# Scratch placement for the half-partition fold of the norm's square sums, in the scalar and vector engines' residual code

A Trainium2 kernel in raw Bass, reviewed for correctness before it was run.

## The reference

~~~python
import jax, jax.numpy as jnp
from jax import lax
import numpy as np
D_MODEL = 1024
BATCH = 1
SEQ = 512
DEPTH = 2
N_MIXERS = 2
N_HGRN_LAYERS = (DEPTH + 1) // 2
N_ATTN_LAYERS = DEPTH // 2
HGRN_EXPAND = 128
HGRN_HEADS = D_MODEL // HGRN_EXPAND
HGRN_KEY_DIM = HGRN_EXPAND
HGRN_VAL_DIM = D_MODEL // HGRN_HEADS
HGRN_QK_WIDTH = HGRN_HEADS * HGRN_KEY_DIM
HGRN_V_WIDTH = HGRN_HEADS * HGRN_VAL_DIM
HGRN_IN_WIDTH = 2 * HGRN_QK_WIDTH + 2 * HGRN_V_WIDTH
HGRN_CHUNK = 64
ATTN_HEAD_DIM = 128
DILATED_GROUPS = ((128, 1), (512, 4), (2048, 16))
HEADS_PER_GROUP = 4
N_GROUPS = len(DILATED_GROUPS)
ATTN_HEADS = HEADS_PER_GROUP * N_GROUPS
ATTN_WIDTH = ATTN_HEADS * ATTN_HEAD_DIM
ROPE_THETA = 10000.0
D_FF = ((8 * D_MODEL // 3 + 255) // 256) * 256
NORM_EPS = 1e-6
def rmsnorm(x, gain):
    xf = x.astype(jnp.float32)
    y = xf * lax.rsqrt(jnp.mean(xf * xf, axis=-1, keepdims=True) + NORM_EPS)
    return (y * gain.astype(jnp.float32)).astype(x.dtype)
def rope_tables(seq_len):
    inv_freq = 1.0 / (ROPE_THETA ** (jnp.arange(0, ATTN_HEAD_DIM, 2, dtype=jnp.float32) / ATTN_HEAD_DIM))
    pos = jnp.arange(seq_len, dtype=jnp.float32)
    ang = pos[:, None] * inv_freq[None, :]
    return jnp.cos(ang)[:, None, :], jnp.sin(ang)[:, None, :]
def apply_rope(x, cos, sin):
    xf = x.astype(jnp.float32)
    x1, x2 = jnp.split(xf, 2, axis=-1)
    out = jnp.concatenate([x1 * cos - x2 * sin, x2 * cos + x1 * sin], axis=-1)
    return out.astype(x.dtype)
def hgrn2_mixer(u, w_in, lower_bound, out_gain, w_out):
    B, S, _ = u.shape
    H, K, V, C = HGRN_HEADS, HGRN_KEY_DIM, HGRN_VAL_DIM, HGRN_CHUNK
    proj = u @ w_in
    q, f, i, g = jnp.split(proj, [HGRN_QK_WIDTH, 2 * HGRN_QK_WIDTH, 2 * HGRN_QK_WIDTH + HGRN_V_WIDTH], axis=-1)
    lb = lower_bound.astype(jnp.float32)
    forget = lb + (1.0 - lb) * jax.nn.sigmoid(f.astype(jnp.float32))
    key = 1.0 - forget
    log_f = jnp.log(forget)
    query = jax.nn.silu(q.astype(jnp.float32))
    value = i.astype(jnp.float32)
    def to_chunks(t, d):
        return t.reshape(B, S // C, C, H, d).transpose(1, 0, 3, 2, 4)
    xs = (to_chunks(query, K), to_chunks(key, K), to_chunks(value, V), to_chunks(log_f, K))
    causal = jnp.tril(jnp.ones((C, C), dtype=bool))[:, :, None]
    def chunk_step(state, inp):
        qc, kc, vc, gc = inp
        b = jnp.cumsum(gc, axis=2)
        o_inter = jnp.einsum('bhck,bhkv->bhcv', qc * jnp.exp(b), state)
        diff = b[:, :, :, None, :] - b[:, :, None, :, :]
        decay = jnp.exp(jnp.where(causal, diff, -jnp.inf))
        scores = jnp.einsum('bhtk,bhsk,bhtsk->bhts', qc, kc, decay)
        o_intra = jnp.einsum('bhts,bhsv->bhtv', scores, vc)
        b_last = b[:, :, -1, :]
        k_to_end = kc * jnp.exp(b_last[:, :, None, :] - b)
        new_state = jnp.exp(b_last)[..., None] * state + jnp.einsum('bhck,bhcv->bhkv', k_to_end, vc)
        return new_state, o_inter + o_intra
    state0 = jnp.zeros((B, H, K, V), dtype=jnp.float32)
    _, o = lax.scan(chunk_step, state0, xs)
    o = o.transpose(1, 0, 3, 2, 4).reshape(B, S, H, V)
    o = rmsnorm(o, out_gain)
    o = o * jax.nn.silu(g.astype(jnp.float32)).reshape(B, S, H, V)
    return o.reshape(B, S, H * V).astype(u.dtype) @ w_out
def dilated_window_group(q, k, v, window, dilation):
    B, S, Hg, D = q.shape
    span = window // dilation
    L = S // dilation
    nb = -(-L // span)
    Lp = nb * span
    def to_blocks(t):
        t = t.reshape(B, L, dilation, Hg, D).transpose(0, 2, 3, 1, 4)
        t = jnp.pad(t, ((0, 0), (0, 0), (0, 0), (0, Lp - L), (0, 0)))
        return t.reshape(B, dilation, Hg, nb, span, D)
    qb, kb, vb = to_blocks(q), to_blocks(k), to_blocks(v)
    def with_prev(t):
        prev = jnp.pad(t, ((0, 0), (0, 0), (0, 0), (1, 0), (0, 0), (0, 0)))[:, :, :, :-1]
        return jnp.concatenate([prev, t], axis=4)
    kw, vw = with_prev(kb), with_prev(vb)
    scores = jnp.einsum('bdhnqe,bdhnke->bdhnqk', qb, kw, preferred_element_type=jnp.float32) * (D ** -0.5)
    blk = jnp.arange(nb)[:, None, None] * span
    qpos = blk + jnp.arange(span)[None, :, None]
    kpos = blk - span + jnp.arange(2 * span)[None, None, :]
    mask = (kpos <= qpos) & (kpos >= qpos - span) & (kpos >= 0)
    scores = jnp.where(mask, scores, -jnp.inf)
    m = jnp.max(scores, axis=-1, keepdims=True)
    p = jnp.exp(scores - m)
    l = jnp.sum(p, axis=-1, keepdims=True)
    out = jnp.einsum('bdhnqk,bdhnke->bdhnqe', p, vw.astype(jnp.float32)) / l
    lse = (m + jnp.log(l))[..., 0]
    out = out.reshape(B, dilation, Hg, Lp, D)[:, :, :, :L].transpose(0, 3, 1, 2, 4).reshape(B, S, Hg, D)
    lse = lse.reshape(B, dilation, Hg, Lp)[:, :, :, :L].transpose(0, 3, 1, 2).reshape(B, S, Hg)
    return out, lse
def dilated_attention_mixer(u, w_qkv, w_out, cos, sin):
    B, S, _ = u.shape
    qkv = (u @ w_qkv).reshape(B, S, 3, ATTN_HEADS, ATTN_HEAD_DIM)
    q = apply_rope(qkv[:, :, 0], cos, sin)
    k = apply_rope(qkv[:, :, 1], cos, sin)
    v = qkv[:, :, 2]
    outs, lses = [], []
    for gi, (window, dilation) in enumerate(DILATED_GROUPS):
        hs = slice(gi * HEADS_PER_GROUP, (gi + 1) * HEADS_PER_GROUP)
        o_g, lse_g = dilated_window_group(q[:, :, hs], k[:, :, hs], v[:, :, hs], window, dilation)
        outs.append(o_g)
        lses.append(lse_g)
    o = jnp.stack(outs, axis=2)
    lse = jnp.stack(lses, axis=2)
    alpha = jax.nn.softmax(lse, axis=2)
    o = (o * alpha[..., None]).reshape(B, S, ATTN_WIDTH).astype(u.dtype)
    return o @ w_out
def swiglu_ffn(u, w_in, w_down):
    gate, up = jnp.split(u @ w_in, 2, axis=-1)
    return (jax.nn.silu(gate) * up) @ w_down
def first_inputs(seed: int = 0) -> dict:
    key = jax.random.key(seed)
    ks = jax.random.split(key, 13)
    f32 = jnp.float32
    def dense(k, shape, fan_in):
        return jax.random.normal(k, shape, f32) * (fan_in ** -0.5)
    def gain(k, shape):
        return 1.0 + 0.02 * jax.random.normal(k, shape, f32)
    return {
        "x": jax.random.normal(ks[0], (BATCH, SEQ, D_MODEL), f32),
        "norm_mix": gain(ks[1], (DEPTH, D_MODEL)),
        "norm_ffn": gain(ks[2], (DEPTH, D_MODEL)),
        "hgrn_w_in": dense(ks[3], (N_HGRN_LAYERS, D_MODEL, HGRN_IN_WIDTH), D_MODEL),
        "hgrn_lb_logits": 0.5 * jax.random.normal(ks[4], (DEPTH + 1, HGRN_QK_WIDTH), f32),
        "hgrn_out_norm": gain(ks[5], (N_HGRN_LAYERS, HGRN_VAL_DIM)),
        "hgrn_w_out": dense(ks[6], (N_HGRN_LAYERS, HGRN_V_WIDTH, D_MODEL), HGRN_V_WIDTH),
        "attn_w_qkv": dense(ks[7], (N_ATTN_LAYERS, D_MODEL, 3 * ATTN_WIDTH), D_MODEL),
        "attn_w_out": dense(ks[8], (N_ATTN_LAYERS, ATTN_WIDTH, D_MODEL), ATTN_WIDTH),
        "ffn_w_in": dense(ks[9], (DEPTH, D_MODEL, 2 * D_FF), D_MODEL),
        "ffn_w_down": dense(ks[10], (DEPTH, D_FF, D_MODEL), D_FF),
        "final_norm": gain(ks[11], (D_MODEL,)),
    }
def first_block(x, norm_mix, norm_ffn, hgrn_w_in, hgrn_lb_logits, hgrn_out_norm, hgrn_w_out,
              attn_w_qkv, attn_w_out, ffn_w_in, ffn_w_down, final_norm):
    lb_table = jnp.cumsum(jax.nn.softmax(hgrn_lb_logits.astype(jnp.float32), axis=0), axis=0)
    cos, sin = rope_tables(x.shape[1])
    h = x
    for layer in range(DEPTH):
        u = rmsnorm(h, norm_mix[layer])
        if layer % N_MIXERS == 0:
            a = layer // N_MIXERS
            mix = hgrn2_mixer(u, hgrn_w_in[a], lb_table[layer], hgrn_out_norm[a], hgrn_w_out[a])
        else:
            a = layer // N_MIXERS
            mix = dilated_attention_mixer(u, attn_w_qkv[a], attn_w_out[a], cos, sin)
        h = h + mix
        h = h + swiglu_ffn(rmsnorm(h, norm_ffn[layer]), ffn_w_in[layer], ffn_w_down[layer])
    return rmsnorm(h, final_norm)
DEPTH_2 = 1
D_RNN = D_MODEL
RG_HEADS = 4
RG_BLOCK = D_RNN // RG_HEADS
RG_C = 8.0
CONV4_WIDTH = 4
D_CONV = D_MODEL
CONV3_WIDTH = 3
D_FF_2 = ((8 * D_MODEL + 3 * 256 - 1) // (3 * 256)) * 256
PLE_DIM = 256
EPS = 1e-6
IN_SPLITS = (D_RNN, D_RNN, D_CONV, D_CONV, D_CONV, D_MODEL, D_MODEL)
W_IN = sum(IN_SPLITS)
IN_OFFSETS = tuple(int(v) for v in np.cumsum(IN_SPLITS)[:-1])
def rmsnorm_2(x, g):
    xf = x.astype(jnp.float32)
    y = xf * lax.rsqrt(jnp.mean(xf * xf, axis=-1, keepdims=True) + EPS)
    return (y * g.astype(jnp.float32)).astype(x.dtype)
def causal_depthwise_conv(x, w):
    k_w = w.shape[0]
    t = x.shape[1]
    xp = jnp.pad(x, ((0, 0), (k_w - 1, 0), (0, 0)))
    y = xp[:, 0:t] * w[0]
    for k in range(1, k_w):
        y = y + xp[:, k:k + t] * w[k]
    return y
def block_diag_linear(x, w, b):
    bsz, t, _ = x.shape
    xh = x.reshape(bsz, t, RG_HEADS, RG_BLOCK)
    y = jnp.einsum("bthi,hij->bthj", xh, w) + b
    return y.reshape(bsz, t, RG_HEADS * RG_BLOCK)
def rg_lru(x, w_r, b_r, w_i, b_i, lam):
    r = jax.nn.sigmoid(block_diag_linear(x, w_r, b_r).astype(jnp.float32))
    i = jax.nn.sigmoid(block_diag_linear(x, w_i, b_i).astype(jnp.float32))
    log_a = -RG_C * r * jax.nn.softplus(-lam.astype(jnp.float32))
    a = jnp.exp(log_a)
    mult = jnp.sqrt(-jnp.expm1(2.0 * log_a))
    u = mult * (i * x.astype(jnp.float32))
    def step(h, au):
        a_t, u_t = au
        h = a_t * h + u_t
        return h, h
    h0 = jnp.zeros((x.shape[0], x.shape[2]), jnp.float32)
    _, hs = lax.scan(step, h0, (jnp.swapaxes(a, 0, 1), jnp.swapaxes(u, 0, 1)))
    return jnp.swapaxes(hs, 0, 1).astype(x.dtype)
def hybrid_layer(x, p_i, g_mix, w_in, conv4_w, conv4_b, w_rg_r, b_rg_r, w_rg_i, b_rg_i,
                 lru_lambda, conv3_w, w_out, g_ffn, w_gate_up, w_down, g_ple, w_ple_gate, w_ple):
    h = rmsnorm_2(x, g_mix)
    z = h @ w_in
    rnn_x, rnn_y, conv_b, conv_c, conv_x, gate_rnn, gate_conv = jnp.split(z, IN_OFFSETS, axis=-1)
    rnn_x = causal_depthwise_conv(rnn_x, conv4_w) + conv4_b
    y_rnn = jax.nn.gelu(rnn_y) * rg_lru(rnn_x, w_rg_r, b_rg_r, w_rg_i, b_rg_i, lru_lambda)
    y_conv = conv_b * causal_depthwise_conv(conv_c * conv_x, conv3_w)
    merged = jax.nn.sigmoid(gate_rnn) * y_rnn + jax.nn.sigmoid(gate_conv) * y_conv
    x = x + merged @ w_out
    h = rmsnorm_2(x, g_ffn)
    g, u = jnp.split(h @ w_gate_up, 2, axis=-1)
    x = x + (jax.nn.silu(g) * u) @ w_down
    gate = jax.nn.sigmoid(rmsnorm_2(x, g_ple) @ w_ple_gate)
    x = x + gate * (p_i @ w_ple)
    return x
def second_inputs(seed: int = 0) -> dict:
    key = jax.random.key(seed)
    ks = jax.random.split(key, 20)
    def nrm(k, shape, fan_in):
        return jax.random.normal(k, shape, jnp.float32) * (fan_in ** -0.5)
    def gain(k, shape):
        return 1.0 + 0.05 * jax.random.normal(k, shape, jnp.float32)
    def bias(k, shape):
        return 0.02 * jax.random.normal(k, shape, jnp.float32)
    x = jax.random.normal(ks[0], (BATCH, SEQ, D_MODEL), jnp.float32)
    p = jax.random.normal(ks[1], (DEPTH_2, BATCH, SEQ, PLE_DIM), jnp.float32)
    g_mix = gain(ks[2], (DEPTH_2, D_MODEL))
    w_in = nrm(ks[3], (DEPTH_2, D_MODEL, W_IN), D_MODEL)
    conv4_w = nrm(ks[4], (DEPTH_2, CONV4_WIDTH, D_RNN), CONV4_WIDTH)
    conv4_b = bias(ks[5], (DEPTH_2, D_RNN))
    w_rg_r = nrm(ks[6], (DEPTH_2, RG_HEADS, RG_BLOCK, RG_BLOCK), RG_BLOCK)
    b_rg_r = bias(ks[7], (DEPTH_2, RG_HEADS, RG_BLOCK))
    w_rg_i = nrm(ks[8], (DEPTH_2, RG_HEADS, RG_BLOCK, RG_BLOCK), RG_BLOCK)
    b_rg_i = bias(ks[9], (DEPTH_2, RG_HEADS, RG_BLOCK))
    a_c = jax.random.uniform(ks[10], (DEPTH_2, D_RNN), jnp.float32, minval=0.9, maxval=0.999)
    a0 = a_c ** (1.0 / RG_C)
    lru_lambda = jnp.log(a0) - jnp.log1p(-a0)
    conv3_w = nrm(ks[11], (DEPTH_2, CONV3_WIDTH, D_CONV), CONV3_WIDTH)
    w_out = nrm(ks[12], (DEPTH_2, D_MODEL, D_MODEL), D_MODEL)
    g_ffn = gain(ks[13], (DEPTH_2, D_MODEL))
    w_gate_up = nrm(ks[14], (DEPTH_2, D_MODEL, 2 * D_FF_2), D_MODEL)
    w_down = nrm(ks[15], (DEPTH_2, D_FF_2, D_MODEL), D_FF_2)
    g_ple = gain(ks[16], (DEPTH_2, D_MODEL))
    w_ple_gate = nrm(ks[17], (DEPTH_2, D_MODEL, D_MODEL), D_MODEL)
    w_ple = nrm(ks[18], (DEPTH_2, PLE_DIM, D_MODEL), PLE_DIM)
    g_final = gain(ks[19], (D_MODEL,))
    return {"x": x, "p": p, "g_mix": g_mix, "w_in": w_in, "conv4_w": conv4_w,
            "conv4_b": conv4_b, "w_rg_r": w_rg_r, "b_rg_r": b_rg_r, "w_rg_i": w_rg_i,
            "b_rg_i": b_rg_i, "lru_lambda": lru_lambda, "conv3_w": conv3_w, "w_out": w_out,
            "g_ffn": g_ffn, "w_gate_up": w_gate_up, "w_down": w_down, "g_ple": g_ple,
            "w_ple_gate": w_ple_gate, "w_ple": w_ple, "g_final": g_final}
def second_block(x, p, g_mix, w_in, conv4_w, conv4_b, w_rg_r, b_rg_r, w_rg_i, b_rg_i,
              lru_lambda, conv3_w, w_out, g_ffn, w_gate_up, w_down, g_ple, w_ple_gate,
              w_ple, g_final):
    for i in range(DEPTH_2):
        x = hybrid_layer(x, p[i], g_mix[i], w_in[i], conv4_w[i], conv4_b[i], w_rg_r[i],
                         b_rg_r[i], w_rg_i[i], b_rg_i[i], lru_lambda[i], conv3_w[i], w_out[i],
                         g_ffn[i], w_gate_up[i], w_down[i], g_ple[i], w_ple_gate[i], w_ple[i])
    return rmsnorm_2(x, g_final)
def setup_inputs(seed=0):
    out = dict(first_inputs(seed))
    for name, value in second_inputs(seed + 1).items():
        if name != "x":
            out[name + "_2"] = value
    return out
def reference(
    x, norm_mix, norm_ffn, hgrn_w_in, hgrn_lb_logits, hgrn_out_norm, hgrn_w_out, attn_w_qkv,
    attn_w_out, ffn_w_in, ffn_w_down, final_norm, p_2, g_mix_2, w_in_2, conv4_w_2, conv4_b_2,
    w_rg_r_2, b_rg_r_2, w_rg_i_2, b_rg_i_2, lru_lambda_2, conv3_w_2, w_out_2, g_ffn_2,
    w_gate_up_2, w_down_2, g_ple_2, w_ple_gate_2, w_ple_2, g_final_2,
):
    x = first_block(
        x, norm_mix, norm_ffn, hgrn_w_in, hgrn_lb_logits, hgrn_out_norm, hgrn_w_out, attn_w_qkv,
        attn_w_out, ffn_w_in, ffn_w_down, final_norm,
    )
    return second_block(
        x, p_2, g_mix_2, w_in_2, conv4_w_2, conv4_b_2, w_rg_r_2, b_rg_r_2, w_rg_i_2, b_rg_i_2,
        lru_lambda_2, conv3_w_2, w_out_2, g_ffn_2, w_gate_up_2, w_down_2, g_ple_2, w_ple_gate_2,
        w_ple_2, g_final_2,
    )
_drawn_inputs = setup_inputs
def setup_inputs(seed=0):
    import zlib
    import numpy as np
    out = dict(_drawn_inputs(seed))
    spreads = {}
    factors = {'hgrn_out_norm': 3.08,
     'b_rg_r_2': 61.482,
     'b_rg_i_2': 32.893,
     'g_ple_2': 7.301,
     'norm_ffn': 3.586,
     'attn_w_qkv': 3.229,
     'attn_w_out': 3.226}
    for name, (base, spread) in spreads.items():
        noise = np.random.default_rng([zlib.crc32(name.encode()), seed]).standard_normal(out[name].shape)
        drawn = base * np.exp(spread * noise) if base else spread * noise
        out[name] = __import__('jax').numpy.asarray(drawn.astype(out[name].dtype))
    for name, factor in factors.items():
        out[name] = (out[name] * factor).astype(out[name].dtype)
    return out
~~~

## The kernel before

This version failed with a data race:

~~~text
RaceCondition: Single-core race (core 0)
WRITE(sq) without proper synchronization with prior op WRITE(sq) which is Activation instruction #495, but this WRITE is only synchronized with Activation instructions through #494.
Prior Instruction I-1579 : ACT Activation wait:S[sum_added]>=46 out=[dt.float32@sq_set+512:[[1024, 128], [1, 512]]] in=[dt.float32@h_set+3584:[[4096, 128], [1, 512]], 0, dt.float32@vecs_set+39:[[185, 128], [1, 1]], 0] func=ActivationFunctionType.Square  update:S[sq_ready]++1
Current Instruction I-1581 : ACT Activation wait:S[sum_added]>=47 out=[dt.float32@sq_set+512:[[1024, 64], [1, 512]]] in=[dt.float32@ssq_set+32768:[[512, 64], [1, 512]], 0, 1, 0] func=ActivationFunctionType.Copy  update:S[sum_turned]++1
~~~

Parts that the change does not touch are left out, as marked.

~~~python
from contextlib import ExitStack
import itertools
import numpy as np
import concourse.bass as bass
from concourse import mybir
F32 = mybir.dt.float32
F32R = mybir.dt.float32r
U8 = mybir.dt.uint8
ALU = mybir.AluOpType
ACT = mybir.ActivationFunctionType
AX_X = mybir.AxisListType.X
P = 128
HP = P // 2
S = 512
DM = 1024
KC = DM // P
DFF = 2816
FT = DFF // P
TT = S // P
HG = 8
AH = 12
GH = 4
PLE = 256
PANEL = 2048
HALF = PANEL // KC
LEAST_BLOCK = 16
CUT = 32
LEVELS = (64, 32, 16, 8, 4, 2, 1)
EPS = 1e-6
ATT_SCALE = 128 ** -0.5
MASKED = -1e30
RG_C = 8.0
V_NORM = 0
V_LB = V_NORM + 9 * KC
V_HG = V_LB + 3 * KC
V_C4W = V_HG + 1
V_C4B = V_C4W + 4 * KC
V_BR = V_C4B + KC
V_BI = V_BR + KC
V_LAM = V_BI + KC
V_C3W = V_LAM + KC
V_ALL = V_C3W + 3 * KC
# ... lines 43 to 66 left out
GAIN = [V_NORM + KC * m for m in range(5)] + [V_NORM + KC * (m + 1) for m in range(5, 8)]
TWIN = 4
OUT_SPLIT = 6
WARM = 10
def splits_before(m):
    return m - 1 + (m > TWIN)
PAN = panel_plan()
GRP = group_plan()
PAIRS = HG // 2
STEPS = len(LEVELS) + 1
# ... lines 77 to 82 left out
MIX = mixer_order()
HOUT = len(MIX)
LATE_HEADS = 5
TWO_LEVELS = 2
LEVEL_SLICES = ((0, 4, 3, 3, 3, 3, 3, 5), (0, 3, 3, 3, 3, 4, 3, 5), (0, 4, 3, 3, 3, 3, 2, 3), (0, 3, 2, 3, 2, 2, 2, 1))
HEAD_STEPS = {1: ((0, 0),), 2: ((0, 1),), 3: ((0, 2),), 4: ((0, 3), (1, 0)), 5: ((1, 1),), 6: ((1, 2),), 7: ((1, 3),)}
SLICES_BEFORE = [0] + list(itertools.accumulate(n for row in LEVEL_SLICES for n in row))
# ... lines 90 to 115 left out
FIRST_CUTS = (0, 1, 2, 4, 6, KC)
FIRST_PIECES = list(zip(FIRST_CUTS, FIRST_CUTS[1:]))
FAC_LO = 32
def build(nc, wall, x_t, p_t, vecs_d, ident_d, cs_d, lmask_d, amask_d, sel_d, out_t):
    with ExitStack() as ctx:
        UNIT = 4 * S
        def sb(name, shape, dt=F32):
            return ctx.enter_context(nc.sbuf_tensor(name, shape, dt))
        def sem(name):
            return ctx.enter_context(nc.semaphore(name))
# ... lines 126 to 128 left out
        w_lo = sb("w_lo", [P, 2, PANEL], F32R)
        sq = sb("sq", [P, 2, S])
        region = {"un": (nc.sbuf_base + 31) // 32 * 32, "sq": (nc.sbuf_base + 31) // 32 * 32 - 2 * UNIT}
        un = sb("un", [P, 2, S])
        ssq = sb("ssq", [P, S])
        region["ssq2"] = (nc.sbuf_base + 31) // 32 * 32
        ssq2 = sb("ssq2", [P, S])
        rstd2 = sb("rstd2", [P, S])
        rstd = sb("rstd", [P, S])
# ... lines 138 to 151 left out
        cols = sb("cols", [P, 8, TT])
        k_endt, state = (t[:, 0:3 * P].rearrange("p (c d) -> p c d", d=P) for t in (ssq, ssq2))
        sb("pad", [P, 16])
        region["u"] = (nc.sbuf_base + 31) // 32 * 32
# ... lines 156 to 176 left out
        scores = [scores_of_pair[n // 2][:, (n % 2) * S:(n % 2 + 1) * S] for n in range(4)]
        lmask_f = place("lmask_f", "a", 41, [P, len(LEVELS) + 1, P])
        first_raw = [place(f"first_raw{p}", "a", 16 + 20 * p, [P, PANEL]) for p in range(2)]
        first_whi = [place(f"first_whi{p}", "a", 28 - 28 * p, [P, PANEL], F32R) for p in range(2)]
        first_wlo = [place(f"first_wlo{p}", "a", 32 - 24 * p, [P, PANEL], F32R) for p in range(2)]
        first_sq = place("first_sq", "a", 20, [P, KC, S])
        aqk = place("aqk", "a", 0, [P, 2 * AH, S])
        av = place("av", "a", 24, [P, 3, TT, S])
        o_raw = place("o_raw", "a", 0, [P, AH, S])
        ao_hi = place("ao_hi", "a", 12, [P, AH, S], F32R)
        ao_lo = place("ao_lo", "a", 24, [P, AH, S], F32R)
        cs = place("cs", "a", 36, [P, 2, S])
        rot = place("rot", "a", 38, [P, 2, S])
        s_ab = [place("s_a", "a", 40, [P, TT, P]), place("s_b", "a", 41, [P, TT, P])]
        av_moved = [place(f"av_moved{n}", *(("un", n - 2) if n // 2 else ("a", 42 + n)), [P, S]) for n in range(TT)]
        pt_a = place("pt_a", "a", 42, [P, TT, P])
        pt_b = place("pt_b", "a", 43, [P, TT, P])
        sel_r = place("sel_r", "sel", 0, [P, GH, P], F32R)
        erow = place("erow", "a", 12, [GH, 3, S])
        fac = place("fac", "a", 36, [P, 3, S], F32R)
        trow = place("trow", "a", 39, [GH, S])
        x4 = place("x4", "a", 0, [P, KC, S])
        x4_hi = place("x4_hi", "a", 8, [P, KC, S], F32R)
        x4_lo = place("x4_lo", "a", 16, [P, KC, S], F32R)
        rr = place("rr", "a", 24, [P, KC, S])
        cc = place("cc", "a", 32, [P, KC, S])
        m2 = place("m2", "a", 8, [P, KC, S])
        m_hi = place("m_hi", "a", 8, [P, KC, S], F32R)
        m_lo = place("m_lo", "a", 16, [P, KC, S], F32R)
        asq = place("asq", "a", 40, [P, 2, S])
        gel = place("gel", "a", 42, [P, 2, S])
        side = place("side", "a", 0, [P, KC, S])
        sgate = place("sgate", "a", 8, [P, KC, S])
        sq8 = place("sq8", "a", 16, [P, KC, S])
        sum_hi = [place(f"sum_hi{a}", where, 0, [P, S], F32R) for a, where in enumerate(("sq", "un"))]
        sum_lo = [place(f"sum_lo{a}", where, 1, [P, S], F32R) for a, where in enumerate(("sq", "un"))]
        sum_turn = [t[:, 1, :] for t in (sq, un)]
        p_hi = place("p_hi", "ssq2", 0, [P, 2, S], F32R)
        p_lo = place("p_lo", "un", 0, [P, 2, S], F32R)
        PB = [ctx.enter_context(nc.psum_tensor(f"bank{i}", [P, S], F32)) for i in range(8)]
        MS = PB[4]
        def pair(g):
            return PB[2 * (g % 2)], PB[2 * (g % 2) + 1]
        def token_bank(n_th, t):
            return PB[6 + t] if n_th == 0 and t < 2 else PB[(2, 3, 6, 7)[t]] if n_th == 2 else PB[t]
        raw_loaded = [sem("raw_loaded0"), sem("raw_loaded1")]
        x_loaded = [sem(f"x_loaded{j}") for j in range(KC // 2)]
        vecs_loaded = sem("vecs_loaded")
        p_loaded = sem("p_loaded")
        const_loaded = sem("const_loaded")
        cs_loaded = sem("cs_loaded")
        out_stored = sem("out_stored")
        hi_ready = sem("hi_ready")
        lo_ready = sem("lo_ready")
        panel_done = sem("panel_done")
        group_free = sem("group_free")
        consts_ready = sem("consts_ready")
        waits_apart = sem("waits_apart")
        act_chain = sem("act_chain")
        dve_chain = sem("dve_chain")
        masks_ready = sem("masks_ready")
        h_ready = sem("h_ready")
        sq_ready = sem("sq_ready")
        sum_added = sem("sum_added")
        sum_turned = sem("sum_turned")
        sum_folded = sem("sum_folded")
        sum_upper = sem("sum_upper")
        sum_split = sem("sum_split")
        ms_ready = sem("ms_ready")
        columns_done = sem("columns_done")
        columns_scaled = sem("columns_scaled")
        rstd_ready = sem("rstd_ready")
        gains_joined = sem("gains_joined")
# ... lines 250 to 316 left out
        fac_made = sem("fac_made")
        fac_zeroed = sem("fac_zeroed")
        fac_upper = sem("fac_upper")
        sel_ready = sem("sel_ready")
        fac_ready = sem("fac_ready")
        fac_done = sem("fac_done")
        prod_ready = sem("prod_ready")
        aohi_ready = sem("aohi_ready")
        ao_ready = sem("ao_ready")
        rx_scaled = sem("rx_scaled")
        rx_tapped = sem("rx_tapped")
        x4_made = sem("x4_made")
        x4_upper = sem("x4_upper")
        merged_ready = sem("merged_ready")
        mhi_ready = sem("mhi_ready")
        x4_ready = sem("x4_ready")
        decay_ready = sem("decay_ready")
        m2_ready = sem("m2_ready")
        mult_ready = sem("mult_ready")
        ig_ready = sem("ig_ready")
        xi_ready = sem("xi_ready")
        sgc_ready = sem("sgc_ready")
        gel_ready = sem("gel_ready")
        mg_ready = sem("mg_ready")
        lam_exp = sem("lam_exp")
        lb_exp = sem("lb_exp")
        lb_in = sem("lb_in")
        pf_ready = sem("pf_ready")
        sgate_ready = sem("sgate_ready")
        gate_done = sem("gate_done")
        side_done = sem("side_done")
        gained = sem("gained")
        last_part = sem("last_part")
        rstd_out = sem("rstd_out")
        out_ready = sem("out_ready")
        out_ready_pool = sem("out_ready_pool")
        def wait_apart(eng, s, value):
            eng.wait_ge(s, value)
            eng.sem_inc(waits_apart, 1)
        def vec(first, j):
            return vecs[:, first + j:first + j + 1]
        def vec_i(first, i, step, s):
            return vecs[:, bass.ds(i * step + (first + s), 1)]
        def span_of(l):
            return 1 << (l - 1)
        def decay_at(p, l):
            m = span_of(l)
            if m == 1:
                return forget[:]
            at = 2 * S - 4 * S // m
            return decay[p % 2][:, at:at + 2 * S // m]
        def halves_of(t, l):
            m = span_of(l)
            b = t.rearrange("p (n c) -> p n c", c=2 * m)
            return b[:, :, 0:m], b[:, :, m:2 * m]
        def later_half(t, l):
            m = span_of(l)
            return t.rearrange("p (a n c) -> p a n c", a=2 * TT, c=2 * m)[:, :, :, m:2 * m]
        def levels_at(p, l):
            if p >= TWO_LEVELS or l < 2 or p == 0 and l < 4:
                return (l,)
            return (l - 1, l) if l % 2 else ()
        def ahead(p, l):
            return l > 1 and l % 2 and l in levels_at(p, l) and len(levels_at(p, l)) == 2
        def next_at(p, l):
            return (STEPS // 2 - 1) * p + l // 2 - 1
        def quarters_of(t, l):
            b = t.rearrange("p (n c) -> p n c", c=4 * span_of(l))
            return [b[:, :, k * span_of(l):(k + 1) * span_of(l)] for k in range(4)]
        def level_mask(l):
            m = span_of(l)
            t = lmask[:, LEVELS.index(m), :].rearrange("p (a n c) -> p a n c", a=1, c=2 * m)[:, :, :, m:2 * m]
            return t.to_broadcast([P, 2 * TT, P // (2 * m), m])
# ... lines 390 to 438 left out
        def lrow(g):
            return ssq[0:GH, :] if g == 2 else sq[0:GH, g, :]
        def by_four(t):
            return t.rearrange("p (a r) -> p r a", r=TT)
# ... lines 443 to 467 left out
        def _(sp):
# ... lines 469 to 512 left out
            sp.wait_ge(act_ready, 3 * FT)
            sp.dma_start(un[:], p_t.rearrange("(k p) s -> p k s", p=P)).then_inc(p_loaded, 16)
            load_panels(PAN["down2"] + 4, PAN["ple"])
            for p in range(PAN["ple"], PAN["end"]):
# ... lines 517 to 529 left out
        def _(pool):
# ... lines 531 to 581 left out
            def head_lower(hd):
                pool.wait_ge(osq_upper, hd + 1)
                nc.gpsimd.tensor_tensor(sum_lo[1][:], sq[:, hd % 2, :], sum_hi[1][:].bitcast(F32), ALU.subtract)\
                    .then_inc(osq_split, 1)
            nc.gpsimd.memset(ones[:], 1.0).then_inc(consts_ready, 1)
# ... lines 587 to 655 left out
        def _(act):
            ch = Chain(act, act_chain)
            def af(out, in_, func, **k):
                return nc.scalar.activation(out, in_, func, **k)
            def conv(p, i=None, step=2):
                s = p % 2
                if i is None:
                    act.wait_ge(raw_loaded[s], 16 * (p // 2))
                    if p >= 4:
                        act.wait_ge(panel_done, p - 1)
                else:
                    act.wait_ge(raw_loaded[s], i * (8 * step) + 16 * (p // 2))
                    act.wait_ge(panel_done, i * step + (p - 1))
                af(w_hi[:, s, :], raw[:, s, :], ACT.Copy).then_inc(hi_ready, 1)
            def squares(m, j):
                if m == 7:
                    af(sq8[:, j, :], h[:, j, :], ACT.Square).then_inc(sq_ready, 1)
                    return
                for a in range(2 if m == TWIN else 1):
                    n = SQ0[m] + (2 * j + a if m == TWIN else j)
                    if n >= 2:
                        act.wait_ge(sum_added, n - 1)
                    k = {"scale": vec(GAIN[m], j)} if a else {}
                    af(sq[:, n % 2, :], h[:, j, :], ACT.Square, **k).then_inc(sq_ready, 1)
            def gain_of(m, j):
                return vec(GAIN[m] + (KC if m == TWIN else 0), j)
            def upper(m, j):
                if m == 0:
                    if j:
                        act.wait_ge(x_loaded[j // 2], 16)
                else:
                    act.wait_ge(h_ready, KC * (m - 1 if m <= TWIN else m) + j + 1)
                if m == TWIN and j == 0:
                    act.wait_ge(gains_joined, 1)
                af(u_hi[:, j, :], h[:, j, :], ACT.Copy, scale=gain_of(m, j)).then_inc(uhi_ready, 1)
            def turned_sums(m):
                for a in range(2 if m == TWIN else 1):
                    act.wait_ge(sum_added, SQ0[m] + (2 * KC - 1 + a if m == TWIN else KC))
                    af(sum_turn[a][0:HP, :], (ssq2 if a else ssq)[HP:P, :], ACT.Copy).then_inc(sum_turned, 1)
            def upper_sums(m):
                for a in range(2 if m == TWIN else 1):
                    act.wait_ge(sum_folded, splits_before(m) + a + 1)
                    af(sum_hi[a][0:HP, :], (ssq2 if a else ssq)[0:HP, :], ACT.Copy).then_inc(sum_upper, 1)
            def norm_scale(m):
                act.wait_ge(ms_ready, m + 1)
                if m == TWIN:
                    ch.link(af(rstd2[:], MS[:], ACT.Ln, bias=eps[:, 0:1], scale=1.0 / DM))
                    af(rstd2[:], rstd2[:], ACT.Exp, scale=-0.5).then_inc(r4_ready, 1)
                    act.wait_ge(t5_ready, 1)
                    ch.link(af(rstd[:], sq[:, 0, :], ACT.Ln, bias=eps[:, 0:1], scale=1.0 / DM))
                    af(rstd[:], rstd[:], ACT.Exp, scale=-0.5).then_inc(r5_ready, 1)
                    return
                ch.step(af(rstd[:], MS[:], ACT.Ln, bias=eps[:, 0:1], scale=1.0 / DM))
                if m == 0:
                    ch.step(af(rcol[:, 0:TT], PB[5][:, 0:TT], ACT.Ln, bias=eps[:, 0:1], scale=1.0 / DM))
                ch.settle()
                af(rstd[:], rstd[:], ACT.Exp, scale=-0.5).then_inc(rstd_ready, 1)
                if m == 0:
                    ch.link(af(rcol[:, 0:TT], rcol[:, 0:TT], ACT.Exp, scale=-0.5))
            def column_scale():
                act.wait_ge(columns_done, 1)
                bank = PB[5][:, 0:2 * TT * CUT].rearrange("p (k c) -> p k c", c=CUT)
                af(rcol[:], bank[:, :, 0], ACT.Copy).then_inc(columns_scaled, 1)
                act.wait_ge(columns_scaled, 1)
            def residual(p0, per, m, ahead=False):
                for q in range(4):
                    for t in range(per - 1):
                        conv(p0 + per * q + t + 2)
                    if ahead and q < 2:
                        conv(p0 + per * (q + 1) + 1)
                    for j in (2 * q, 2 * q + 1):
                        upper(m, j)
                    if not (ahead and q < 2):
                        conv(p0 + per * (q + 1) + 1)
                    for j in (2 * q, 2 * q + 1):
# ... lines 731 to 734 left out
            def ffn(f, m):
                for s in range(2):
# ... lines 737 to 739 left out
                    act.wait_ge(sgin_ready, FT * f + s + 1)
                    af(sq[:, s, :], sq[:, s, :], ACT.Silu).then_inc(sg_ready, 1)
                with act.Fori(0, FT // 2 - 1) as i:
                    for s in range(2):
                        conv(PAN[f"up{f}"] + s + 4, i)
                        act.wait_ge(sgin_ready, i * 2 + (FT * f + s + 3))
                        af(sq[:, s, :], sq[:, s, :], ACT.Silu).then_inc(sg_ready, 1)
                residual(PAN[f"down{f}"], 3, m + 1)
            act.dma_start(vecs[:], vecs_d).then_inc(vecs_loaded, 16)
            act.wait_ge(consts_ready, 1)
            ch.link(af(eps[:], ones[:, 0:1], ACT.Copy, scale=EPS))
            def first_squares(j):
                af(first_sq[:, j, :], h[:, j, :], ACT.Square).then_inc(sq_ready, 1)
            act.wait_ge(vecs_loaded, 16)
            act.wait_ge(x0_loaded, 16)
            for n, (a, b) in enumerate(FIRST_PIECES):
                for j in range(a, b):
                    upper(0, j)
                for p in range(2):
                    act.wait_ge(first_loaded[p][n], 16)
                    af(first_whi[p][:, a * HALF:b * HALF], first_raw[p][:, a * HALF:b * HALF], ACT.Copy)\
                        .then_inc(first_hi, 1)
                if n in (2, 3):
# ... lines 763 to 786 left out
            def by_tokens(p0, g, n_th, col, tile):
                conv(p0 + 2)
                for t in range(TT):
                    if t < TT - 1:
                        act.wait_ge(tok_done, (TT - 1) * n_th + t + 1)
                    else:
                        act.wait_ge(panel_done, p0 + 2)
                    ins = af(tile(t), token_bank(n_th, t)[:], ACT.Copy, scale=rcol[:, col + t:col + t + 1])
                    if t % 2:
                        ins.then_inc(group_free, 1)
# ... lines 797 to 799 left out
            def keys_by_token(hd):
                act.wait_ge(ket_done, hd + 1)
                if hd:
                    act.wait_ge(kv_done, hd if hd < HG - 1 else hd - 1)
                af(keys_turned(hd), key_bank(hd)[:, 0:3 * P].rearrange("p (c d) -> p c d", d=P), ACT.Copy)\
                    .then_inc(ket_ready, 1)
            def head_squares(hd):
                act.wait_ge(o_done, hd + 1)
                if hd > 1:
                    act.wait_ge(oms_done, hd - 1)
                af(sq[:, hd % 2, :], tail_bank(hd)[:], ACT.Square).then_inc(osq_ready, 1)
                act.wait_ge(osq_ready, hd + 1)
                if hd:
                    act.wait_ge(oms_done, hd)
                af(sum_hi[1][:], sq[:, hd % 2, :], ACT.Copy).then_inc(osq_upper, 1)
            def root_log(hd):
                act.wait_ge(oms_done, hd + 1)
# ... lines 817 to 827 left out
            def head_upper(hd):
                act.wait_ge(o_made, hd - (HG - 2) + 1)
                af(o_hi[:, hd, :], root_bank(hd)[:], ACT.Copy).then_inc(ohi_made, 1)
            for p in range(PAIRS):
                if 0 < p < PAIRS - 1:
# ... lines 833 to 881 left out
            def turned(hd):
                act.wait_ge(pt_done, hd + 1)
                if hd < GH:
                    af(pt_b[:, 1:TT, :], MS[:, P:S].rearrange("p (n c) -> p n c", c=P), ACT.Copy)
                af(turned_scores(hd), turn_bank(hd)[:].rearrange("p (n c) -> p n c", c=P), ACT.Copy)\
                    .then_inc(pt_ready, 1)
            def halves(g, t):
                for c in range(2):
                    bank = qk_banks(g, t)[c]
                    act.wait_ge(qk_ready, 4 * g + t)
                    af(rot[0:64, c, :], bank[64:128, :], ACT.Copy)
                    af(rot[64:128, c, :], bank[0:64, :], ACT.Copy).then_inc(rot_ready, 1)
            def values(g, c):
                if c < TT - 1:
# ... lines 896 to 899 left out
                if (g, c) == (0, TT - 1):
                    act.wait_ge(group_free, GRP["a1"] + 1)
                ins = af(av[:, g, c, :], token_bank(2 + g, c)[:], ACT.Copy, scale=rcol[:, k:k + 1])
                if g == 2:
                    ins.then_inc(v2_taken, 1)
# ... lines 905 to 915 left out
            def attended(hd):
                act.wait_ge(pv_done, hd + 1)
                af(in_order(o_raw[:, hd, :], hd // GH), by_residue(weigh_bank(hd)[:], hd // GH), ACT.Copy)\
                    .then_inc(oraw_ready, 1)
            def weighted_upper(hd):
                act.wait_ge(prod_ready, hd + 1)
                af(ao_hi[:, hd, :], factor_bank(hd)[:], ACT.Copy).then_inc(aohi_ready, 1)
            for t in range(4):
                act.wait_ge(panel_done, PAN["a0"] + t + 1)
# ... lines 925 to 964 left out
            for g in range(3):
                act.wait_ge(fac_made, g + 1)
                af(fac[0:GH, g, :], erow[:, g, :], ACT.Copy).then_inc(fac_upper, 1)
            values(2, 0)
            values(2, 1)
# ... lines 970 to 986 left out
            conv(PAN["rx"] + 2)
            norm_scale(TWIN)
            for t in range(4):
                for c in range(2):
# ... lines 991 to 996 left out
                for j in (2 * t, 2 * t + 1):
                    act.wait_ge(x4_made, j + 1)
                    af(x4_hi[:, j, :], x4[:, j, :], ACT.Copy).then_inc(x4_upper, 1)
            with act.Fori(0, KC // 2) as i:
                for s in range(2):
                    conv(PAN["cx"] + s + 2, i)
            act.wait_ge(group_free, GRP["rg"] + 2)
            for s in range(2):
                for q in range(4):
# ... lines 1006 to 1009 left out
                    for c in range(2):
# ... lines 1011 to 1013 left out
                        else:
                            if j >= 2:
                                act.wait_ge(xi_ready, j - 1)
                            af(un[:, c, :], rg_banks(q)[c][:], ACT.Sigmoid, bias=vec(V_BI, j)).then_inc(ig_ready, 1)
                    if s == 0:
                        ins.then_inc(group_free, 1)
# ... lines 1020 to 1029 left out
            for j in range(KC):
                s = j % 2
                if j >= 2:
                    act.wait_ge(m2_ready, j - 1)
                af(sq[:, s, :], rr[:, j, :], ACT.Tanh, scale=spl[:, 0, j:j + 1]).then_inc(decay_ready, 1)
                af(asq[:, s, :], rr[:, j, :], ACT.Exp, scale=spl[:, 5, j:j + 1]).then_inc(decay_ready, 1)
                af(rr[:, j, :], rr[:, j, :], ACT.Exp, scale=spl[:, 4, j:j + 1]).then_inc(decay_ready, 1)
                conv(PAN["bg"] + j + 2)
                act.wait_ge(bin_ready, j + 1)
                af(un[:, s, :], un[:, s, :], ACT.Tanh, scale=0.5).then_inc(sgc_ready, 1)
                if j == 3:
                    multipliers(0)
# ... lines 1042 to 1044 left out
            for j in range(KC):
# ... lines 1046 to 1048 left out
                act.wait_ge(yin_ready, 2 * j + 2)
                af(sq[:, s, :], sq[:, s, :], ACT.Gelu_apprx_tanh).then_inc(gel_ready, 1)
                af(un[:, s, :], un[:, s, :], ACT.Tanh, scale=0.5).then_inc(gel_ready, 1)
                if j == KC - 1:
                    conv(PAN["yg"] + j + 2)
                act.wait_ge(merged_ready, j + 1)
                af(m_hi[:, j, :], un[:, s, :], ACT.Copy, scale=0.5).then_inc(mhi_ready, 1)
            residual(PAN["rg_out"], 1, 5)
            ffn(2, 5)
            for q in range(4):
# ... lines 1059 to 1062 left out
                for c in range(2):
                    ins = af(side[:, 2 * q + c, :], ple_banks(q)[c][:], ACT.Copy)
                    if q == 0 and c == 0:
                        act.wait_ge(group_free, GRP["ple"] + 2)
# ... lines 1067 to 1114 left out
            last_factor_out(1)
        @block.vector
        def _(dve):
            ch = Chain(dve, dve_chain)
            tt, ts, stt = nc.vector.tensor_tensor, nc.vector.tensor_scalar, nc.vector.scalar_tensor_tensor
            cp = nc.vector.tensor_copy
            def lower(m, j):
                dve.wait_ge(uhi_ready, KC * m + j + 1)
                stt(u_lo[:, j, :], h[:, j, :], vec(GAIN[m] + (KC if m == TWIN else 0), j), u_hi[:, j, :].bitcast(F32),
                    ALU.mult, ALU.subtract).then_inc(u_ready, 1)
            def sums(m, j):
                for a in range(2 if m == TWIN else 1):
                    n = SQ0[m] + (2 * j + a if m == TWIN else j)
                    total = ssq2 if a else ssq
                    dve.wait_ge(sq_ready, n + 1)
                    if j == 0:
                        ins = cp(total[:], sq[:, n % 2, :])
                    else:
                        dve.wait_ge(sum_added, n)
                        ins = tt(total[:], total[:], sq[:, n % 2, :], ALU.add)
                    ins.then_inc(sum_added, 1)
            def residual(p0, g0, per, r, m):
                for q in range(4):
                    dve.wait_ge(panel_done, p0 + per * (q + 1))
                    for c in range(2):
                        j = 2 * q + c
                        tt(h[:, j, :], h[:, j, :], pair(g0 + q)[c][:], ALU.add).then_inc(h_ready, 1)
                    dve.wait_ge(h_ready, KC * r + 2 * q + 2)
                    dve.sem_inc(group_free, 1)
                    for c in range(2):
                        lower(m, 2 * q + c)
                    for c in range(2):
                        sums(m, 2 * q + c)
                for a in range(2 if m == TWIN else 1):
                    total = (ssq2 if a else ssq)[0:HP, :]
                    dve.wait_ge(sum_turned, splits_before(m) + a + 1)
                    tt(total, total, sum_turn[a][0:HP, :], ALU.add).then_inc(sum_folded, 1)
                for a in range(2 if m == TWIN else 1):
                    dve.wait_ge(sum_upper, splits_before(m) + a + 1)
                    tt(sum_hi[a][HP:P, :], (ssq2 if a else ssq)[0:HP, :], sum_hi[a][0:HP, :].bitcast(F32),
                       ALU.subtract).then_inc(sum_split, 1)
            def scaled_pair(g, tiles, ready, before):
                for c in range(2):
                    tt(tiles[c], pair(g)[c][:], rstd[:], ALU.mult).then_inc(ready, 1)
                dve.wait_ge(ready, before + 2)
                dve.sem_inc(group_free, 1)
            def ffn(f, r, m):
                dve.wait_ge(rstd_ready, m + 1)
                with dve.Fori(0, FT // 2) as i:
                    ch.enter(i, 4)
                    for s in range(2):
                        g = GRP[f"up{f}"] + s
                        dve.wait_ge(panel_done, i * 2 + (PAN[f"up{f}"] + s + 1))
                        tt(sq[:, s, :], pair(g)[0][:], rstd[:], ALU.mult).then_inc(sgin_ready, 1)
                        tt(un[:, s, :], pair(g)[1][:], rstd[:], ALU.mult).then_inc(group_free, 1)
                        dve.wait_ge(group_free, i * 2 + (g + 3))
                        dve.wait_ge(sg_ready, i * 2 + (FT * f + s + 1))
                        ch.link(tt(un[:, s, :], un[:, s, :], sq[:, s, :], ALU.mult))
                        ch.link(cp(act_hi[:, i * 2 + s, :], un[:, s, :]))
                        tt(act_lo[:, i * 2 + s, :], un[:, s, :], act_hi[:, i * 2 + s, :].bitcast(F32),
                           ALU.subtract).then_inc(act_ready, 1)
                ch.leave(FT // 2)
                if f == 2:
                    dve.wait_ge(p_loaded, 16)
                    ch.link(cp(p_hi[:], un[:]))
                    tt(p_lo[:], un[:], p_hi[:].bitcast(F32), ALU.subtract).then_inc(pf_ready, 1)
                residual(PAN[f"down{f}"], GRP[f"down{f}"], 3, r, m + 1)
            dve.wait_ge(vecs_loaded, 16)
            def first_sums(j):
                total = PB[6][:]
                dve.wait_ge(sq_ready, j + 1)
                if j == 1:
                    tt(total, first_sq[:, 0, :], first_sq[:, 1, :], ALU.add).then_inc(sum_added, 2)
                elif j:
                    dve.wait_ge(sum_added, j)
                    tt(total if j < KC - 1 else ssq[:], total, first_sq[:, j, :], ALU.add).then_inc(sum_added, 1)
            lower(0, 0)
            lower(0, 1)
# ... lines 1193 to 1202 left out
            for j in range(KC):
                if j + 2 < KC:
                    lower(0, j + 2)
                first_sums(j)
            twin = vecs[:, GAIN[TWIN] + KC:GAIN[TWIN] + 2 * KC]
            tt(twin, vecs[:, GAIN[TWIN]:GAIN[TWIN] + KC], twin, ALU.mult).then_inc(gains_joined, 1)
            dve.wait_ge(lb_exp, 1)
            ch.link(tt(lb[:, 3, :], lb[:, 0, :], lb[:, 1, :], ALU.add))
# ... lines 1211 to 1324 left out
            def last_squares_lower(hd):
                dve.wait_ge(osq_upper, hd + 1)
                tt(sum_lo[1][:], sq[:, hd % 2, :], sum_hi[1][:].bitcast(F32), ALU.subtract).then_inc(osq_split, 1)
            def last_made(hd):
                dve.wait_ge(on_ready, hd + 1)
# ... lines 1330 to 1593 left out
            dve.wait_ge(r4_ready, 1)
            ch.link(tt(sq[:, 0, :], rstd2[:], rstd2[:], ALU.mult))
            tt(sq[:, 0, :], sq[:, 0, :], PB[5][:], ALU.mult).then_inc(t5_ready, 1)
            dve.wait_ge(r5_ready, 1)
            ch.link(tt(rstd[:], rstd[:], rstd2[:], ALU.mult))
# ... lines 1599 to 1626 left out
            for t in range(4):
# ... lines 1628 to 1630 left out
                rx_taps(t)
            ch.link(tt(ssq2[:], rstd[:], rstd[:], ALU.mult))
            x4_lower(3)
            for j in range(KC):
                s, g = j % 2, GRP["cx"] + j
                b, w = pair(g)[0], V_C3W + j
                dve.wait_ge(panel_done, PAN["cx"] + j + 1)
                ch.step(tt(sq[:, s, :], pair(g)[1][:], ssq2[:], ALU.mult))
                stt(h[:, j, :], h[:, j, :], vec(GAIN[TWIN], j), rstd2[:], ALU.mult, ALU.mult).then_inc(h_ready, 1)
                ch.settle()
                ch.link(tt(b[:], b[:], sq[:, s, :], ALU.mult))
                ch.link(ts(cc[:, j, :], b[:], vec(w + 2 * KC, 0), None, ALU.mult))
                ch.link(stt(cc[:, j, 2:S], b[:, 0:S - 2], vec(w, 0), cc[:, j, 2:S], ALU.mult, ALU.add))
                stt(cc[:, j, 1:S], b[:, 0:S - 1], vec(w + KC, 0), cc[:, j, 1:S], ALU.mult, ALU.add)\
                    .then_inc(group_free, 1)
            for j in range(KC):
                dve.wait_ge(ig_ready, j + 1)
                tt(x4[:, j, :], x4[:, j, :], un[:, j % 2, :], ALU.mult).then_inc(xi_ready, 1)
            dve.wait_ge(xi_ready, KC)
            dve.wait_ge(panel_done, PAN["bg"])
# ... lines 1651 to 1655 left out
            for j in range(KC):
                s, g = j % 2, GRP["bg"] + j
                dve.wait_ge(decay_ready, 3 * j + 3)
                stt(m2[:, j, :], asq[:, s, :], 1.0, sq[:, s, :], ALU.add, ALU.mult).then_inc(m2_ready, 1)
                dve.wait_ge(panel_done, PAN["bg"] + j + 1)
                tt(un[:, s, :], pair(g)[1][:], rstd[:], ALU.mult).then_inc(bin_ready, 1)
                tt(gel[:, s, :], pair(g)[0][:], rstd[:], ALU.mult).then_inc(group_free, 1)
                if j >= 4:
# ... lines 1664 to 1666 left out
                dve.wait_ge(sgc_ready, j + 1)
                ch.step(stt(cc[:, j, :], un[:, s, :], 1.0, cc[:, j, :], ALU.add, ALU.mult))
            for j in range(KC):
                s, g = j % 2, GRP["yg"] + j
                dve.wait_ge(panel_done, PAN["yg"] + j + 1)
                tt(sq[:, s, :], pair(g)[0][:], rstd[:], ALU.mult).then_inc(yin_ready, 1)
                tt(un[:, s, :], pair(g)[1][:], rstd[:], ALU.mult).then_inc(yin_ready, 1)
                dve.wait_ge(yin_ready, 2 * j + 2)
                dve.sem_inc(group_free, 1)
                if j < 4:
                    scan(j + 4)
                dve.wait_ge(gel_ready, 2 * j + 2)
                ch.link(stt(un[:, s, :], un[:, s, :], 1.0, sq[:, s, :], ALU.add, ALU.mult))
                ch.link(tt(un[:, s, :], un[:, s, :], rr[:, j, :], ALU.mult))
                tt(un[:, s, :], un[:, s, :], cc[:, j, :], ALU.add).then_inc(merged_ready, 1)
                dve.wait_ge(mhi_ready, j + 1)
                stt(m_lo[:, j, :], un[:, s, :], 0.5, m_hi[:, j, :].bitcast(F32), ALU.mult, ALU.subtract)\
                    .then_inc(mg_ready, 1)
            dve.wait_ge(h_ready, 5 * KC)
# ... lines 1686 to 1696 left out
            for q in range(3):
# ... lines 1698 to 1707 left out
                for j in (2 * q, 2 * q + 1):
                    dve.wait_ge(sq_ready, SQ0[7] + j + 1)
                    if j == 0:
                        ins = cp(ssq[:], sq8[:, j, :])
                    else:
                        dve.wait_ge(sum_added, SQ0[7] + j)
                        ins = tt(ssq[:], ssq[:], sq8[:, j, :], ALU.add)
                    ins.then_inc(sum_added, 1)
                    last_gain(j, j, slice(0, S))
# ... lines 1717 to 1752 left out
        def _(pe):
# ... lines 1754 to 1857 left out
            def norm(m):
                if 0 < m < 7:
                    for a, bank in enumerate((MS, PB[5]) if m == TWIN else (MS,)):
                        pe.wait_ge(sum_split, splits_before(m) + a + 1)
                        ins = mm(bank[:], ones_r[:], sum_hi[a][:])
                else:
                    pe.wait_ge(sum_added, SQ0[m] + KC)
                    ins = mm(MS[:], ones[:], ssq[:])
                if m == 0:
                    for t in range(TT):
# ... lines 1868 to 2303 left out
def kernel(**inputs):
# ... lines 2305 to 2314 left out
    args = [nc.dram_tensor(k, a.shape, mybir.dt.from_np(a.dtype), kind="ExternalInput").ap()
            for k, a in arrays.items()]
    out = nc.dram_tensor("out_t", (DM, S), F32, kind="ExternalOutput").ap()
# ... lines 2318 to 2321 left out
~~~

## The change

Each residual norm folds partitions 64–127 of its square totals onto partitions 0–63, so that the high and low float32r parts fill one 128-row operand and one matmul finishes the sum. The twin norm (`TWIN`) keeps two totals, `ssq` and `ssq2`, whose squares alternate between the two halves of `sq`. The change replaces the fixed `sum_turn` list with `turn_of(m, a)`. The first twin total now turns through `un[0:HP, 1, :]`, and every other total turns through `sq[0:HP, 1, :]`.

~~~diff
--- before.py
+++ after.py
@@ -209,9 +209,8 @@
         sgate = place("sgate", "a", 8, [P, KC, S])
         sq8 = place("sq8", "a", 16, [P, KC, S])
         sum_hi = [place(f"sum_hi{a}", where, 0, [P, S], F32R) for a, where in enumerate(("sq", "un"))]
         sum_lo = [place(f"sum_lo{a}", where, 1, [P, S], F32R) for a, where in enumerate(("sq", "un"))]
-        sum_turn = [t[:, 1, :] for t in (sq, un)]
         p_hi = place("p_hi", "ssq2", 0, [P, 2, S], F32R)
         p_lo = place("p_lo", "un", 0, [P, 2, S], F32R)
         PB = [ctx.enter_context(nc.psum_tensor(f"bank{i}", [P, S], F32)) for i in range(8)]
         MS = PB[4]
@@ -349,8 +348,10 @@
         last_part = sem("last_part")
         rstd_out = sem("rstd_out")
         out_ready = sem("out_ready")
         out_ready_pool = sem("out_ready_pool")
+        def turn_of(m, a):
+            return (un if m == TWIN and a == 0 else sq)[0:HP, 1, :]
         def wait_apart(eng, s, value):
             eng.wait_ge(s, value)
             eng.sem_inc(waits_apart, 1)
         def vec(first, j):
@@ -690,9 +691,9 @@
                 af(u_hi[:, j, :], h[:, j, :], ACT.Copy, scale=gain_of(m, j)).then_inc(uhi_ready, 1)
             def turned_sums(m):
                 for a in range(2 if m == TWIN else 1):
                     act.wait_ge(sum_added, SQ0[m] + (2 * KC - 1 + a if m == TWIN else KC))
-                    af(sum_turn[a][0:HP, :], (ssq2 if a else ssq)[HP:P, :], ACT.Copy).then_inc(sum_turned, 1)
+                    af(turn_of(m, a), (ssq2 if a else ssq)[HP:P, :], ACT.Copy).then_inc(sum_turned, 1)
             def upper_sums(m):
                 for a in range(2 if m == TWIN else 1):
                     act.wait_ge(sum_folded, splits_before(m) + a + 1)
                     af(sum_hi[a][0:HP, :], (ssq2 if a else ssq)[0:HP, :], ACT.Copy).then_inc(sum_upper, 1)
@@ -1147,9 +1148,9 @@
                         sums(m, 2 * q + c)
                 for a in range(2 if m == TWIN else 1):
                     total = (ssq2 if a else ssq)[0:HP, :]
                     dve.wait_ge(sum_turned, splits_before(m) + a + 1)
-                    tt(total, total, sum_turn[a][0:HP, :], ALU.add).then_inc(sum_folded, 1)
+                    tt(total, total, turn_of(m, a), ALU.add).then_inc(sum_folded, 1)
                 for a in range(2 if m == TWIN else 1):
                     dve.wait_ge(sum_upper, splits_before(m) + a + 1)
                     tt(sum_hi[a][HP:P, :], (ssq2 if a else ssq)[0:HP, :], sum_hi[a][0:HP, :].bitcast(F32),
                        ALU.subtract).then_inc(sum_split, 1)
~~~

## The check

The check is the build for the chip, then a run in the instruction-level simulator with its race detector on. The run must end, and the outputs must be finite and agree with the reference within bounds. The ways it can end:

A. it passes
B. a data race: two accesses to the same memory (SBUF, PSUM or DRAM) that nothing orders, a PSUM bank conflict among them
C. a semaphore race: a wait that different increments can meet, or an increment or clear that is not ordered with a wait and can change what the wait sees
D. deadlock or hang: instructions wait on each other for ever, whether the build finds the cycle, the simulator stops, or the run times out
E. NaN or inf turns up in an output or on the way
F. wrong values: finite, but they differ from the reference by more than the check allows
G. a read of memory that was never written or still holds another tile's data, or an access out of bounds
H. the build refuses the kernel: no space, an operand or instruction that the hardware rules do not allow, or a check of the builder such as low-precision accumulation
I. the chip stops the program with an error

## The review, before the run

**The reported race.** `SQ0[TWIN]` is 32, so the twin squares are n = 32..47. The last square of `ssq` is n = 46 in `sq[:, 0, :]`, and the last of `ssq2` is n = 47 in `sq[:, 1, :]`. The a = 0 turn waits `sum_added >= 47`, which covers n = 46 only. Writing `sq[:, 1, :]` there collided with square 47 and with its pending read. The a = 0 turn now writes `un[0:64, 1, :]`, which no square touches.

**`un[0:64, 1, :]` at the a = 0 turn.** Its last visible users are the vector engine's operations in `ffn(1)`, ending with `tt(act_lo[...], un[:, s, :], ...)`. These precede every `sum_added` increment of this residual in the vector queue. The wait for 47 therefore covers them. Earlier users (`av_moved`, the head sums in `sum_lo[1]`) lie before the rewrites of `un` in `ffn(1)`. The DMA of `p_t` into `un` waits `act_ready >= 3 * FT`, which is reached only in the third FFN.

**`sq[0:64, 1, :]` at the a = 1 turn.** It waits `sum_added >= 48`. That increment comes from the vector add that waited `sq_ready >= 48` and read `sq[:, 1, :]`. Both square 47 and its reader are finished and known to the scalar engine.

**Overlap with the split operands.** `sum_hi[0]` is `sq[:, 0, :]` and `sum_hi[1]` is `un[:, 0, :]`. Both turn buffers use index 1, so `upper_sums` and the splits never hit a turned half still to be read. `sum_lo[1]` shares `un[:, 1, :]`, but its visible uses are in the head code, and `norm` reads only `sum_hi`.

**Fold, upper and split.** Each fold waits `sum_turned`. The turn itself waited for the final add, so the vector engine also learns that its own write of `ssq` or `ssq2` has landed. The Trainium skill's "VectorE: DVE Perf Modes" says same-engine order alone does not make a read after write safe, and this chain supplies the semaphore. `upper_sums` waits `sum_folded`, the split waits `sum_upper`, and PE waits `sum_split`.

**Counts.** `splits_before` gives 0, 1, 2, 3 for m = 1..4, then 5 and 6. The twin turns raise `sum_turned` to 4 and 5, matching waits of 4 and 5. Then m = 5 waits for 6 and m = 6 waits for 7. The same arithmetic holds for the other three semaphores. Each is incremented by one engine in order.

**Deadlock.** The scalar engine issues both turns before the uppers, and the vector engine issues both folds before the splits. The turns need only sums already queued, so the visible exchange has no cycle.

**Reuse after the norm.** The vector engine overwrites `sq[:, 0, :]` only after `r4_ready`, which follows `ms_ready` and hence the PE reads. Later writers of index 1 that sit behind `norm_scale(TWIN)` inherit the completed folds through `sum_split`.

**Other norms.** For m = 1, 2, 3, 5 and 6 the function returns the slice used before. The last square is odd (n = 55 for m = 5) and the turn waits for all eight sums. At m = 6 `p_lo` fills `un` and `p_hi` covers `ssq2` and `rstd2`; neither is touched by the a = 0 path. m = 7 takes the plain float32 matmul.

**Shapes and numerics.** `[0:HP, 1, :]` gives the same 64 × 512 view on both sides. Both vector inputs of the fold start at partition 0, so the skill's rule in the same page on inputs in different quadrants is met. Turning is a float32 copy. The high and low parts fill all 128 rows before the ones matmul, so there is no unwritten read.

**Least trusted place.** The twin exchange and everything after it deserve the least trust, because the earlier run stopped there. The rx section, `rstd_ready` accounting around the twin norm, and any leftover use of `sum_turn` lie partly in omitted lines. No visible line contradicts the change.

Chances: A 85%, B 6%, C 1%, D 2%, E 1%, F 3%, G 1%, H 1%, I 0%.

Forecast: A.

## The result

The version passed the check.

## Why

**What the earlier run decided.** The failing pair was the square of `h_set+3584` into `sq_set+512` and the Copy from `ssq_set+32768` into the same half of `sq`. The square reads `h` at j = 7 (7 × 512 = 3584), scaled by `vecs_set+39`, which is `GAIN[TWIN]` + 7, so it is the a = 1 square. Its wait is `>=46`, and `squares` waits for `n - 1`, so n = 47 and `SQ0[TWIN]` is 32. The Copy waits `>=47`, which is `SQ0[m] + (2 * KC - 1 + a ...)` with a = 0, and 32768 is partition 64 of `ssq`.

The 47th `sum_added` comes from the vector add that waited `sq_ready >= 47`, so it covers squares through n = 46. Square 47 was still open, and both instructions wrote `sq[0:64, 1, :]`. Sharing the scalar engine's queue did not count as order.

**The a = 0 turn now.** It keeps its wait of 47 but writes `un[0:HP, 1, :]`. The visible users of that half just before it are the vector operations in `ffn(1)`. They come earlier in the vector queue than the add that raises `sum_added` to 47. The fill of `un` from `p_t` waits `sp.wait_ge(act_ready, 3 * FT)`, a count that only the third FFN reaches.

**The a = 1 turn now.** It waits 48. That increment comes from the add that waited `sq_ready >= 48` and read `sq[:, 1, :]`. Square 47 and its reader are then both finished.

**Why index 1 matters for the second turn.** `upper_sums` writes `sum_hi[0]`, which is `sq[:, 0, :]`, after `sum_folded` reaches `splits_before(4) + 1` = 4. Fold a = 1 raises the count to 5. A second turn kept in `sq[0:64, 0, :]` could be overwritten while that fold still reads it (not run).

**Why `m == TWIN` matters.** At m = 6, `p_lo` fills both halves of `un`, written by `ffn(2)` before that residual. Dropping the test on `m` would put the turned sums over `p_lo` (not run).

**Both sides call one function.** `turned_sums` writes and the vector fold reads `turn_of(m, a)`. Had only the writer changed, the a = 0 fold would have read `sq[0:64, 1, :]`, which holds squares or the second total's turned half, not its own turned half (not run).

**Counts.** `splits_before` gives 3 for the twin, 5 for m = 5 and 6 for m = 6. The waits are 4 and 5, then 6, then 7, and each turn adds one.

**Not settled.** The pass covers this program as a whole. Several code regions are left out, among them the scalar engine's order of turns and uppers in `residual`, so their part rests on the run. No run isolates one half of the swap.

## On a chip

No run on a chip is shown. The Trainium skill's "ScalarE: Activation LUTs" measures errors far from fp32-exact for functions such as `exp` and advises measuring, and this kernel builds its norm scales from `ACT.Ln` and `ACT.Exp`.

## The review in hindsight

The forecast was right. The deciding step was "The a = 0 turn waits `sum_added >= 47`, which covers n = 46 only", followed by checking that the new home of that turn holds no square and that the a = 1 turn waits 48, past the last reader of the squares in `sq[:, 1, :]`.

The review also examined, as far as the printed lines allow, the risk that the move itself created. It looked for earlier and later users of `un[:, 1, :]`, and found that the `p_t` load and `p_lo` belong to the third FFN and to m = 6, where the function still returns `sq`.

One small gap is that it states `SQ0[TWIN]` as 32 without giving its source. The failing run's text yields it: the square at j = 7 with a = 1 waits `>=46`, so its n is 47. With that derivation the numbers would rest on printed evidence. The conclusion is unaffected.

## What to carry to other kernels

When a scratch buffer is shared with a ping-pong pair, work out which item each wait count covers, and compare it with the last item written to that half. A count that proves one total complete may say nothing about the other total's last square, and two overlapping writes from the scalar or vector engine's queue still need a wait or an explicit drain between them in the race detector's eyes. When scratch is moved to another buffer, list that buffer's users before and after, for every value of the parameter that selects it, and have writer and reader take the address from one function.
